# A change to a kernel

A Trainium2 kernel in raw Bass for eight cores. Each change is traced through the code before it is run; then its result is given, and at the end why.

## The inputs

From the reference program:

~~~python
D_MODEL = 1024
BATCH = 4
SEQ = 4096
DEPTH = 1
HEAD_DIM = 64
HEADS_PER_GROUP = D_MODEL // 128
ATT_GROUPS = ((128, 1), (512, 4), (2048, 16))
N_ATT_GROUPS = len(ATT_GROUPS)
N_ATT_HEADS = N_ATT_GROUPS * HEADS_PER_GROUP
ATT_WIDTH = N_ATT_HEADS * HEAD_DIM
ATT_OUT_WIDTH = HEADS_PER_GROUP * HEAD_DIM
ROT_DIM = HEAD_DIM // 4
ROPE_THETA = 500000.0
Q_BLOCK = 128
POOL_WINDOWS = (2, 4, 8, 16)
POOL_GROUPS = len(POOL_WINDOWS)
POOL_GROUP_WIDTH = D_MODEL // 8
POOL_WIDTH = POOL_GROUPS * POOL_GROUP_WIDTH
IN_WIDTH = 3 * ATT_WIDTH + POOL_WIDTH + 2 * D_MODEL
D_FF = -(-8 * D_MODEL // (3 * 256)) * 256
NORM_EPS = 1e-6
kernel_name = "hybrid_dilated_attn_pool_gated_block"
def setup_inputs(seed: int = 0) -> dict:
    key = jax.random.key(seed)
    ks = jax.random.split(key, 16)
    f32 = jnp.float32
    def dense(k, shape, fan_in):
        return jax.random.normal(k, shape, f32) * (fan_in ** -0.5)
    def gain(k, shape):
        return jnp.ones(shape, f32) + 0.02 * jax.random.normal(k, shape, f32)
    return {
        "x": jax.random.normal(ks[0], (BATCH, SEQ, D_MODEL), f32),
        "norm_mix": gain(ks[1], (DEPTH, D_MODEL)),
        "w_in": dense(ks[2], (DEPTH, D_MODEL, IN_WIDTH), D_MODEL),
        "w_pool_group": dense(ks[3], (DEPTH, POOL_GROUPS, POOL_GROUP_WIDTH, POOL_GROUP_WIDTH), POOL_GROUP_WIDTH),
        "pool_scale": gain(ks[4], (DEPTH, POOL_WIDTH)),
        "w_att_branch": dense(ks[5], (DEPTH, ATT_OUT_WIDTH, D_MODEL), ATT_OUT_WIDTH),
        "w_pool_branch": dense(ks[6], (DEPTH, POOL_WIDTH, D_MODEL), POOL_WIDTH),
        "w_out": dense(ks[7], (DEPTH, D_MODEL, D_MODEL), D_MODEL),
        "norm_ffn": gain(ks[8], (DEPTH, D_MODEL)),
        "w_ffn_gate": dense(ks[9], (DEPTH, D_MODEL, D_FF), D_MODEL),
        "w_ffn_up": dense(ks[10], (DEPTH, D_MODEL, D_FF), D_MODEL),
        "w_ffn_down": dense(ks[11], (DEPTH, D_FF, D_MODEL), D_FF),
        "norm_final": gain(ks[12], (D_MODEL,)),
    }
~~~

## The kernel

This version passes the check below. Parts that the changes do not touch are left out, as marked.

~~~python
import numpy as np
import concourse.bass as bass
import concourse.mybir as mybir
from concourse.bass_utils import run_bass_kernel_spmd
from contextlib import ExitStack
F32 = mybir.dt.float32
BF16 = mybir.dt.bfloat16
ALU = mybir.AluOpType
AF = mybir.ActivationFunctionType
D = 1024
S = 4096
NT = 2048
DFF = 2816
NJ = 22
EPS = 1e-6
GROUPS = ((128, 1), (512, 4), (2048, 16))
NBLK = (17, 20, 32)
KT_OFF = (0, 2176, 4736)
VS_OFF = (0, 17 * 192, 37 * 192)
BASE = 16512
NW = 52512
UT_H, UT_O, ATT = 0, 8192, 16384
CST, MSK, ONE = 20480, 20608, 21120
R = 21504
XS, SQ_P0, RS_P0 = 21504, 33792, 37888
A0 = 21248
QK_OFF = (A0, A0 + 2112, A0 + 4416)
V_OFF = (A0 + 7488, A0 + 9120, A0 + 11040)
ACC = A0 + 14112
WP = A0 + 18208
PT = A0 + 21280
RP, RPS, RT1, RT2 = A0 + 22816, A0 + 23584, A0 + 24352, A0 + 25120
TABO = A0 + 25888
NTMP = A0 + 29632
POOLT, MERGED, TMPB = 29696, 33792, 41984
ACTT, RS2 = 8192, 19456
FT, WGU, WD, SQ2, SIL, OST = 29696, 33792, 39936, 46080, 48128, 49152
LQK = (4224, 4608, 6144)
TOFF = (0, 2112, 4416)
class Tok:
    __slots__ = ("sem", "val")
    def __init__(self, sem, val):
        self.sem, self.val = sem, val
class DSem:
    def __init__(self, sem):
        self.sem, self.cnt = sem, 0
class Prog:
    ENGS = ("pe", "act", "dve", "pool", "sp")
    CE = ("pe", "act", "dve")
    def __init__(self, nc, es):
        self.nc, self.es = nc, es
        self.ops = {e: [] for e in self.ENGS}
        self.esem = {e: es.enter_context(nc.semaphore("es_" + e)) for e in self.CE}
        self.ecnt = {e: 0 for e in self.CE}
        self.seen = {e: {} for e in self.ENGS}
        self.nsem = 0
        self.dma_out = []
    def dsem(self):
        self.nsem += 1
        return DSem(self.es.enter_context(self.nc.semaphore(f"ds{self.nsem}")))
    def _waits(self, eng, after):
        waits = []
        for t in after:
# ... lines 64 to 68 left out
            self.seen[eng][k] = t.val
            waits.append((t.sem, t.val))
        return waits
    def op(self, eng, fn, after=()):
        waits = self._waits(eng, after)
        self.ecnt[eng] += 1
        self.ops[eng].append((waits, fn, (self.esem[eng], 1)))
        return Tok(self.esem[eng], self.ecnt[eng])
    def dma(self, q, out, in_, ds, after=()):
        waits = self._waits(q, after)
        ds.cnt += 16
        self.ops[q].append((waits, lambda e: e.dma_start(out=out, in_=in_), (ds.sem, 16)))
        t = Tok(ds.sem, ds.cnt)
        self.dma_out.append(t)
        return t
    def wait(self, eng, after):
        waits = self._waits(eng, after)
        if waits:
            self.ops[eng].append((waits, None, None))
    def barrier(self):
        best = {}
        for t in self.dma_out:
            if id(t.sem) not in best or best[id(t.sem)].val < t.val:
                best[id(t.sem)] = t
        toks = [Tok(self.esem[e], self.ecnt[e]) for e in self.CE if self.ecnt[e] > 0] + list(best.values())
        self.dma_out = []
        for e in self.ENGS:
            self.wait(e, toks)
    def emit(self):
        with self.nc.Block() as block:
            for e, deco in (("pe", block.tensor), ("act", block.scalar), ("dve", block.vector),
                            ("pool", block.gpsimd), ("sp", block.sync)):
                ops = self.ops[e]
                def body(eng, ops=ops):
                    for waits, fn, inc in ops:
                        for s, v in waits:
                            eng.wait_ge(s, v)
                        if fn is not None:
                            ins = fn(eng)
                            if inc is not None:
                                ins.then_inc(inc[0], inc[1])
                deco(body)
def own_dst(ap, d, m):
    if d == 1:
        return ap[:, 512 * m:512 * m + 512]
    w = 512 // d
    return ap.rearrange("p (r i) -> p r i", r=d)[:, :, w * m:w * m + w]
def by_residue(ap, d):
    return ap if d == 1 else ap.rearrange("p (i r) -> p r i", r=d)
def chunk_view(ap, g, m):
    if g == 0:
        return ap[:, 512 * m:512 * m + 512]
    if g == 1:
        return ap[:, m:2048:4]
    return ap.rearrange("p (i r) -> p r i", r=16)[:, 4 * m:4 * m + 4, :]
def chunk_cont(ap, g):
    return ap.rearrange("p (r i) -> p r i", r=4) if g == 2 else ap
def by_residue_dst(ap, d):
    return ap if d == 1 else ap.rearrange("p (r i) -> p r i", r=d)
def build_program():
    nc = bass.Bass("TRN2", target_bir_lowering=False)
    dr = lambda n, s, k="ExternalInput": nc.dram_tensor(n, list(s), F32, kind=k).ap()
    T = dict(
        xT=dr("xT", [D, 4096]), w_in=dr("w_in", [D, 7168]), tab=dr("tab", [128, 7488]), cst=dr("cst", [128, 128]),
        msk=dr("msk", [128, 1024]), wpg=dr("wpg", [128, 512]), wab=dr("wab", [512, D]), wpb=dr("wpb", [512, D]),
        wout=dr("wout", [D, D]), wgu=dr("wgu", [D, 2 * DFF]), wd=dr("wd", [DFF, D]),
        oT=dr("oT", [D, NT], "ExternalOutput"),
        rin=nc.dram_tensor("rin", [2, 32 * 6144], BF16, kind="Internal").ap(),
        rout=nc.dram_tensor("rout", [2, 32 * 6144], BF16, kind="Internal").ap())
    with ExitStack() as es:
        P = Prog(nc, es)
        _body(nc, es, P, T)
        P.emit()
    return nc
def _body(nc, es, P, T):
    xT, w_in, tab, cst, msk, wpg, wab, wpb, wout, wgu, wd, oT, rin, rout = [
        T[k] for k in ("xT", "w_in", "tab", "cst", "msk", "wpg", "wab", "wpb", "wout", "wgu", "wd", "oT", "rin", "rout")]
    nview = [0]
    def at(name, off, n, dt):
        return nc.alloc_sbuf_tensor_at(name, [128, n], dt, offset=BASE + 4 * off)[:, :]
    ps_s = es.enter_context(nc.psum_tensor("ps_s", [128, 1024], F32))
    ps_o = es.enter_context(nc.psum_tensor("ps_o", [128, 1024], F32))
    ps_p = es.enter_context(nc.psum_tensor("ps_p", [128, 2048], F32))
    PSB = [ps_s[:, 0:512], ps_s[:, 512:1024], ps_o[:, 0:512], ps_o[:, 512:1024]] + \
          [ps_p[:, 512 * i:512 * i + 512] for i in range(4)]
    def f32(name, off, n):
        nview[0] += 1
        return at(f"{name}{nview[0]}", off, n, F32)
    def bf(name, off, n):
        nview[0] += 1
        return at(f"{name}{nview[0]}", off, n, BF16)
    def mm(out, lhsT, rhs, start, stop, after=()):
        return P.op("pe", lambda e: e.matmul(out, lhsT=lhsT, rhs=rhs, start=start, stop=stop), after)
    def mmx(out, lhsT, rhs, start, stop, after=()):
        return P.op("pe", lambda e: e.matmul(out, lhsT=lhsT, rhs=rhs, start=start, stop=stop,
                                             skip_group_check=True), after)
    def act(out, in_, func, after=(), **kw):
        return P.op("act", lambda e: e.activation(out=out, in_=in_, func=func, **kw), after)
    def tt(out, in0, in1, op, after=()):
        return P.op("dve", lambda e: e.tensor_tensor(out=out, in0=in0, in1=in1, op=op), after)
    def stt(out, in0, scalar, in1, op0, op1, after=()):
        return P.op("dve", lambda e: e.scalar_tensor_tensor(out=out, in0=in0, scalar=scalar, in1=in1,
                                                            op0=op0, op1=op1), after)
    uth = at("uth", UT_H, 16384, BF16).rearrange("p (c t) -> p c t", c=8)
    uto = at("uto", UT_O, 16384, BF16).rearrange("p (c t) -> p c t", c=8)
    att = at("att", ATT, 8192, BF16).rearrange("p (c t) -> p c t", c=4)
    cstv = at("cst_s", CST, 128, F32)
    mskv = at("msk_s", MSK, 1024, BF16)
    onev = at("one_s", ONE, 128, BF16)
    tabv = at("tab_s", TABO, 7488, BF16)
    wpv = [at(f"wp{i}", WP + 1536 * i, 3072, BF16).rearrange("p (c n) -> p c n", c=8) for i in range(2)]
    t_cst = P.dma("sp", cstv, cst, P.dsem())
    t_msk = P.dma("pool", mskv, msk, P.dsem())
    t_tab = P.dma("pool", tabv, tab, P.dsem())
    t_one = P.op("dve", lambda e: e.memset(onev, 1.0))
    w_inv = w_in.rearrange("(c p) n -> p c n", p=128)
    d_wp = [P.dsem(), P.dsem()]
    t_wp = [P.dma("pool", wpv[u], w_inv[:, :, 384 * u:384 * u + 384], d_wp[u]) for u in range(2)]
    def rms_stats(src_fn, sqv, rsv, psb, after, rs_after=()):
        ts = []
        after = list(after) + [Tok(P.esem["pe"], P.ecnt["pe"])]
        for c in range(8):
            ts.append(act(sqv[:, c, :], src_fn(c), AF.Square, after=after))
        t = None
        for c in range(8):
            t = mm(psb[:], onev, sqv[:, c, :], c == 0, c == 7, after=[ts[c], t_one] + list(after))
        t = act(rsv, psb[:], AF.Ln, after=[t, t_cst] + list(rs_after), scale=1.0 / D, bias=cstv[:, 96:97])
        t = act(rsv, rsv, AF.Exp, after=[t], scale=-0.5)
        return t
    xTv = xT.rearrange("(c p) t -> p c t", p=128)
    xs = [at(f"xs{i}", XS + i * 4096, 4096, F32).rearrange("p (c t) -> p c t", c=8) for i in range(3)]
    sqv2 = [at(f"sq{j}", SQ_P0 + j * 2048, 4096, BF16).rearrange("p (c t) -> p c t", c=8) for j in range(2)]
    rsv2 = [at(f"rs{j}", RS_P0 + 512 * j, 512, F32) for j in range(2)]
    d_x = [P.dsem(), P.dsem(), P.dsem()]
    xs_free = [[], [], []]
    rs_free = [[], []]
    for tg in range(8):
        i = tg % 3
        j = tg % 2
        t_ld = P.dma("sp", xs[i], xTv[:, :, tg * 512:(tg + 1) * 512], d_x[i], after=xs_free[i])
        t_rs = rms_stats(lambda c: xs[i][:, c, :], sqv2[j], rsv2[j], PSB[tg % 2], [t_ld], rs_after=rs_free[j])
        dst = uth if tg < 4 else uto
        col = (tg % 4) * 512
        tl = []
        for c in range(8):
            tl.append(stt(dst[:, c, col:col + 512], xs[i][:, c, :], cstv[:, c:c + 1], rsv2[j],
                          ALU.mult, ALU.mult, after=[t_rs, t_cst]))
        xs_free[i] = [tl[-1]]
        rs_free[j] = [tl[-1]]
    P.barrier()
    qk = [at(f"qk{g}", QK_OFF[g], LQK[g], BF16) for g in range(3)]
    vs = [at(f"v{g}", V_OFF[g], NBLK[g] * 192, BF16).rearrange("p (b k) -> p b k", k=192) for g in range(3)]
    acc = [at(f"acc{e}", ACC + 2048 * e, 2048, F32) for e in range(2)]
    pts = [at(f"pt{i}", PT + 512 * i, 1024, BF16) for i in range(3)]
    rp, rps = at("rp", RP, 1536, BF16), at("rps", RPS, 1536, BF16)
    rt1, rt2 = at("rt1", RT1, 768, F32), at("rt2", RT2, 768, F32)
    ntm = [at(f"ntm{i}", NTMP + 512 * i, 512, F32) for i in range(2)]
    t_ones = None
    for g in range(3):
        t_ones = P.op("dve", lambda e, g=g: e.memset(vs[g][:, :, 64:128], 1.0))
    bank_free = [None] * 4
    nbank = [0]
    slot_free = [None] * 3
    t_v = [None] * 12
    t_rope = [None] * 12
    def take_bank():
        k = nbank[0] % 4
        nbank[0] += 1
        return k, PSB[4 + k]
    def qk_item(u, wcol, src, col, n, dst, d):
        def emit():
            k, ps = take_bank()
            t = None
            for c in range(8):
                t = mm(ps[:, 0:n], wpv[u % 2][:, c, wcol:wcol + 128], src[:, c, col:col + n], c == 0, c == 7,
                       after=[t_wp[u], bank_free[k]])
            bank_free[k] = act(dst, by_residue(ps[:, 0:n], d), AF.Copy, after=[t, slot_free[u % 3]])
        return emit
    def v_item(u, batch):
        g = u % 3
        d = GROUPS[g][1]
        def emit():
            k, ps = take_bank()
            t = None
            for i, (b, src, s0) in enumerate(batch):
                for c in range(8):
                    t = mm(ps[:, i * 128:(i + 1) * 128], src[:, c, s0:s0 + 127 * d + 1:d], wpv[u % 2][:, c, 256:384],
                           c == 0, c == 7, after=[t_wp[u], bank_free[k]])
            nb, b0 = len(batch), batch[0][0]
            outv = vs[g][:, b0:b0 + nb, :].rearrange("p b (h k) -> p b h k", k=64)[:, :, 0:3:2, :]
            inv = ps[:, 0:nb * 128].rearrange("p (b h k) -> p b h k", b=nb, h=2)
            t_v[u] = bank_free[k] = P.op("dve", lambda e: e.tensor_copy(out=outv, in_=inv), [t, slot_free[g]])
        return emit
    d_r = [P.dsem() for _ in range(4)]
    rope_free = [None]
    def rope_gather(u):
        g = u % 3
        n = LQK[g]
        s = rin[u % 2, 0:32 * n]
        rows = s.rearrange("(q x) -> q x", x=n)
        fine = s.rearrange("(p x) -> p x", x=n // 4)
        t_q = Tok(P.esem["act"], P.ecnt["act"])
        for e in range(2):
            t = P.dma("sp", rows[16 * e:16 * e + 16, :], qk[g][64 * e:64 * e + 16, :], d_r[0], after=[t_q])
        t2 = P.dma("sp", rp[:, 0:n // 4], fine, d_r[1], after=[t, rope_free[0]])
        for e in range(2):
            for h in range(2):
                o, i = 64 * e + 32 * h, 64 * e + 32 - 32 * h
                t2 = P.dma("sp", rps[o:o + 32, 0:n // 4], fine[i:i + 32, :], d_r[1])
        return t2
    def rope_turn(u, t_in):
        g = u % 3
        n = LQK[g]
        h = n // 8
        t = None
        for j in range(2):
            c = slice(j * h, j * h + h)
            tc = tabv[:, TOFF[g] + j * h:TOFF[g] + j * h + h]
            tsn = tabv[:, TOFF[g] + n // 4 + j * h:TOFF[g] + n // 4 + j * h + h]
            t1 = tt(rt1[:, 0:h], rp[:, c], tc, ALU.mult, after=[t_in, t_tab, t])
            t2 = tt(rt2[:, 0:h], rps[:, c], tsn, ALU.mult, after=[t])
            t = tt(rp[:, c], rt1[:, 0:h], rt2[:, 0:h], ALU.add, after=[t1, t2])
        s = rout[u % 2, 0:32 * n]
        ts = P.dma("sp", s.rearrange("(p x) -> p x", x=n // 4), rp[:, 0:n // 4], d_r[2], after=[t])
        rows = s.rearrange("(q x) -> q x", x=n)
        for e in range(2):
            t_rope[u] = P.dma("sp", qk[g][64 * e:64 * e + 16, :], rows[16 * e:16 * e + 16, :], d_r[3], after=[ts])
        rope_free[0] = ts
    def unit_items(u):
        g = u % 3
        d = GROUPS[g][1]
        h = 128 * d
        items = []
        for typ in range(2):
            for m in range(4):
                items.append(qk_item(u, 128 * typ, uto, 512 * m, 512, own_dst(qk[g][:, 2048 * typ:2048 * typ + 2048], d, m), d))
        if g == 2:
            for m in range(4):
                items.append(qk_item(u, 128, uth, 512 * m, 512, own_dst(qk[g][:, 4096:6144], d, m), d))
        else:
            items.append(qk_item(u, 128, uth, 2048 - h, h, by_residue_dst(qk[g][:, 4096:4096 + h], d), d))
        nqk = len(items)
        blocks = []
        for b in range(16):
            r, qb = divmod(b, 16 // d)
            blocks.append((b, uto, r + h * qb))
        for r in range(d):
            blocks.append((16 + r, uth, 2048 - h + r))
        for b0 in range(0, len(blocks), 4):
            items.append(v_item(u, blocks[b0:b0 + 4]))
        return items, nqk
    s_free = [None]
    pt_free = [None] * 3
    o_free = [None, None]
    acc_t = [None, None]
    att_done = [None, None]
    nstep = [0]
    pend = []
    nt_free = [None, None]
    def step_blocks(g, s):
        if g == 1:
# ... lines 330 to 337 left out
    def scores(u, s):
        g = u % 3
        i = nstep[0] % 3
        nstep[0] += 1
        t = None
        for q, (b, pb) in enumerate(step_blocks(g, s)):
            for kb, c0 in ((pb, 0), (b, 128)):
                for e in range(2):
                    pr = slice(64 * e, 64 * e + 64)
                    o = 512 * e + 256 * q + c0
                    t = mm(ps_s[:, o:o + 128], qk[g][pr, 2048 + 128 * kb:2048 + 128 * kb + 128],
                           qk[g][pr, 128 * b:128 * b + 128], True, True, after=[t_rope[u], s_free[0]])
        t = act(pts[i], ps_s[:, :], AF.Exp, after=[t, pt_free[i]], scale=0.125)
        s_free[0] = t
        mk = mask_of(g, s)
        for e in range(2):
            pe_ = pts[i][:, 512 * e:512 * e + 512]
            t_m = tt(pe_, pe_, mk, ALU.mult, after=[t, t_msk])
        pend.append((u, s, i, t_m))
    def weighted(item):
        u, s, i, t_m = item
        g = u % 3
        sp = u // 3
        m = s // 2
        tl = None
        for q, (b, pb) in enumerate(step_blocks(g, s)):
            for e in range(2):
                c = 256 * (s % 2) + 128 * q
                o = ps_o[:, 512 * e + c:512 * e + c + 128]
                p0 = 512 * e + 256 * q
                mmx(o, vs[g][:, pb, 64 * e:64 * e + 128], pts[i][:, p0:p0 + 128], s % 2 == 0 and q == 0, False,
                    after=[t_m, t_v[u], t_ones, o_free[e]])
                tl = mmx(o, vs[g][:, b, 64 * e:64 * e + 128], pts[i][:, p0 + 128:p0 + 256], False,
                         s % 2 == 1 and q == 1)
        pt_free[i] = tl
        if s == 7:
            slot_free[g] = tl
        if s % 2 == 0:
            return
        for e in range(2):
            po = ps_o[:, 512 * e:512 * e + 512]
            av = chunk_view(acc[e], g, m)
            if g == 0:
                acc_t[e] = o_free[e] = act(av, po, AF.Copy, after=[tl] + att_done)
            else:
                acc_t[e] = o_free[e] = tt(av, chunk_cont(po, g), av, ALU.add, after=[tl, acc_t[e]])
        if g == 2:
            j = m % 2
            nt = ntm[j]
            den = [acc[0][64:128, :], acc[1][0:64, :]]
            for e in range(2):
                t = act(chunk_cont(nt[64 * e:64 * e + 64, :], 2), chunk_view(den[e], 2, m), AF.Ln,
                        after=[acc_t[e], nt_free[j]])
            t = act(nt, nt, AF.Exp, after=[t], scale=-1.0)
            for e in range(2):
                pr = slice(64 * e, 64 * e + 64)
                att_done[e] = tt(chunk_view(att[pr, sp, :], 2, m), chunk_view(acc[e][pr, :], 2, m),
                                 chunk_cont(nt[pr, :], 2), ALU.mult, after=[t])
            nt_free[j] = att_done[1]
    steps = [(u, s) for u in range(12) for s in range(8)]
    ready = [None] * 12
    later = []
    n_item = 0
    credit = 0.0
    RATE = 96.0 / 183.0
    def do_step():
        u, s = steps.pop(0)
        scores(u, s)
        if len(pend) > 1:
            weighted(pend.pop(0))
    for u in range(12):
        items, nqk = unit_items(u)
        for k, item in enumerate(items):
            item()
            n_item += 1
            if k == nqk - 1:
                t_in = rope_gather(u)
                later.append((n_item + 6, u, t_in))
            if later and n_item >= later[0][0]:
                _, u_, t_ = later.pop(0)
                rope_turn(u_, t_)
                ready[u_] = n_item + 6
            credit = min(credit + RATE, 3.0)
            if credit >= 1.0 and steps and ready[steps[0][0]] is not None and ready[steps[0][0]] <= n_item:
                credit -= 1.0
                do_step()
        if u + 2 < 12:
            t_wp.append(P.dma("pool", wpv[u % 2], w_inv[:, :, 384 * (u + 2):384 * (u + 3)], d_wp[u % 2],
                              after=[Tok(P.esem["pe"], P.ecnt["pe"])]))
    zw = at("zw", WP, 4096, BF16).rearrange("p (c n) -> p c n", c=8)
    wpgv = at("wpgs", WP + 2048, 512, BF16)
    d_b = P.dsem()
    t_pe = Tok(P.esem["pe"], P.ecnt["pe"])
    P.dma("pool", zw, w_inv[:, :, 4608:5120], d_b, after=[t_pe])
    t_zw = t_wpg = P.dma("pool", wpgv, wpg, d_b)
    while later:
        _, u_, t_ = later.pop(0)
        rope_turn(u_, t_)
    while steps:
        do_step()
    while pend:
        weighted(pend.pop(0))
    P.barrier()
    ht = [f32("ht_", UT_H + c * 2048, 2048) if c < 4 else f32("ht_", R + (c - 4) * 2048, 2048) for c in range(8)]
    d_h = P.dsem()
    t_h = [None] * 8
    for c in range(4, 8):
        t_h[c] = P.dma("sp", ht[c], xT[c * 128:(c + 1) * 128, 2048:4096], d_h)
    poolt = bf("poolt_", POOLT, 4 * 2048).rearrange("p (c t) -> p c t", c=4)
    merged = bf("merged_", MERGED, 8 * 2048).rearrange("p (c t) -> p c t", c=8)
    pre = [bf("pre_", WP + 2304 + i * 256, 512) for i in range(4)]
    o = WP + 3328
    zbuf = [[f32("zbuf_", o + (2 * i + k) * 528, 528) for k in range(2)] for i in range(4)]; o += 4224
    ta, tb = f32("ta_", o, 528), f32("ta_", o + 528, 528); o += 1056
# ... lines 452 to 455 left out
    for gz in range(4):
        t = None
        for c in range(8):
            t = mm(PSB[gz][:, 0:16], zw[:, c, gz * 128:(gz + 1) * 128], uth[:, c, 2032:2048], c == 0, c == 7,
                   after=[t_zw])
        halo_tok[gz] = act(zbuf[gz][0][:, 0:16], PSB[gz][:, 0:16], AF.Copy, after=[t])
        psz_free[gz] = halo_tok[gz]
    t_halo = Tok(P.esem["pe"], P.ecnt["pe"])
    for c in range(4):
        t_h[c] = P.dma("sp", ht[c], xT[c * 128:(c + 1) * 128, 2048:4096], d_h, after=[t_halo])
    t_h = [t_h[3]] * 8
    pre_free = [None] * 4
    ppfree = [None] * 4
    zb_free = [[None, None] for _ in range(4)]
    b1_pend = []
    tab_last = [None]
    def b1_pool(item):
        gz, cols, t_p = item
        psp = PSB[4 + gz]
        t_m = mm(psp[:], wpgv[:, gz * 128:(gz + 1) * 128], pre[gz], True, True,
                 after=[t_p, t_wpg, ppfree[gz]])
        pre_free[gz] = t_m
        ppfree[gz] = act(poolt[:, gz, cols], psp[:], AF.Copy, after=[t_m], scale=cstv[:, 24 + gz:25 + gz])
    for tg in range(4):
        cols = slice(tg * 512, tg * 512 + 512)
# ... lines 481 to 543 left out
        for tg in range(4):
# ... lines 545 to 585 left out
    C = dict(gi=0, di=0, oi=0, ofree2=[None] * 4)
    def norm_a(src_fn, after):
        return [act(sq2[:, c, :], src_fn(c), AF.Square, after=after) for c in range(8)]
    def norm_b(ts, psb, rsv):
        t = None
        for c in range(8):
            t = mm(psb[:], onev, sq2[:, c, :], c == 0, c == 7, after=[ts[c], t_one])
        t_ln = act(rsv, psb[:], AF.Ln, after=[t, t_cst], scale=1.0 / D, bias=cstv[:, 96:97])
        t_ex = act(rsv, rsv, AF.Exp, after=[t_ln], scale=-0.5)
        return t, t_ln, t_ex
    def all_toks():
        return [Tok(P.esem[e], P.ecnt[e]) for e in ("pe", "act", "dve")]
    def make_c1(pp, first_after, ft_after):
        st = {}
        def src(tl_):
            tg = 2 * pp + tl_
            return lambda c: ht[c][:, tg * 512:tg * 512 + 512]
        def fin(tl_, t_ex):
            tg = 2 * pp + tl_
            for c in range(8):
                st["t_ft"] = stt(ftv[:, c, tl_ * 512:tl_ * 512 + 512], ht[c][:, tg * 512:tg * 512 + 512],
                                 cstv[:, 8 + c:9 + c], rs2[tl_], ALU.mult, ALU.mult, after=[t_ex] + list(ft_after))
        def s0():
            st["ts"] = norm_a(src(0), first_after() if callable(first_after) else first_after)
        def s1():
            t_mm, t_ln, t_ex = norm_b(st["ts"], PSB[0], rs2[0])
            fin(0, t_ex)
            st["ts"] = norm_a(src(1), [t_mm, Tok(P.esem["dve"], P.ecnt["dve"])])
# ... lines 614 to 617 left out
    def make_c4(pp):
        st = {}
        def src(tl_):
            tg = 2 * pp + tl_
            return lambda c: ht[c][:, tg * 512:tg * 512 + 512]
        def fin(tl_, t_ex):
            tg = 2 * pp + tl_
            cols = slice(tg * 512, tg * 512 + 512)
            for c in range(8):
# ... lines 627 to 631 left out
                out_toks.append(ostfree[k])
        def s0():
            st["ts"] = norm_a(src(0), all_toks())
        def s1():
# ... lines 636 to 723 left out
    steps, st0 = make_c1(0, all_toks, [])
    bfree = [None] * 6
    it = 0
    for tg in range(4):
        cols = slice(tg * 512, tg * 512 + 512)
# ... lines 729 to 749 left out
    fstats = dict(n=0, last=[None, None], pre=t_pre)
    P.wait("act", t_pre)
    c3(1, {}, stats=fstats)
    for tl_ in range(2):
        tg = 2 + tl_
        cols = slice(tg * 512, tg * 512 + 512)
        t_ln = act(rs2[tl_], PSB[tl_][:], AF.Ln, after=[fstats["last"][tl_], t_cst], scale=1.0 / D, bias=cstv[:, 96:97])
# ... lines 757 to 765 left out
            out_toks.append(P.dma("sp", oT[c * 128:(c + 1) * 128, cols], slot, dsem_, after=[t_o]))
    best = {}
    for t_ in out_toks:
        if id(t_.sem) not in best or best[id(t_.sem)].val < t_.val:
            best[id(t_.sem)] = t_
    P.wait("sp", list(best.values()))
_NC_CACHE = {}
def _host_consts(hf):
    f32 = np.float32
    inv_freq = 500000.0 ** (-(np.arange(0, 16, 2, dtype=np.float64)) / 16.0)
    pos = np.concatenate([np.arange(2048) + (hf - 1) * 2048, np.arange(2048) + hf * 2048]).astype(np.float64)
    ang = pos[None, :] * inv_freq[:, None]
    cs, sn = np.cos(ang).astype(f32), np.sin(ang).astype(f32)
    tab = np.zeros((128, 7488), f32)
    for g, (_, d) in enumerate(GROUPS):
        h = 128 * d
        own = 2048 + np.arange(2048).reshape(2048 // d, d).T.reshape(-1)
        halo = 2048 - h + np.arange(h).reshape(128, d).T.reshape(-1)
        cols = np.concatenate([own, own, halo])
        n = len(cols) // 4
        for p in range(128):
            row, quarter = (p // 4) % 16, p % 4
            at = cols[quarter * n:quarter * n + n]
            tab[p, TOFF[g]:TOFF[g] + n] = cs[row % 8][at]
            tab[p, TOFF[g] + n:TOFF[g] + 2 * n] = sn[row % 8][at] * (-1.0 if row < 8 else 1.0)
    k = np.arange(128)[:, None]
    q = np.arange(128)[None, :]
    mprev = (q <= k).astype(f32)
    mdiag = (q >= k).astype(f32)
    msk = np.concatenate([mprev * hf, mdiag, mprev * hf, mdiag, mprev, mdiag, mprev, mdiag], axis=1).astype(f32)
    return tab, msk
def make_in_maps(x, norm_mix, w_in, w_pool_group, pool_scale, w_att_branch, w_pool_branch,
# ... lines 798 to 801 left out
    cols = []
    for sp in range(4):
# ... lines 804 to 808 left out
    cols = np.concatenate(cols)
    w_in_r = np.ascontiguousarray(w_in0[:, cols])
    wg = np.asarray(w_ffn_gate, f32)[0].reshape(D, NJ, 128)
    wu = np.asarray(w_ffn_up, f32)[0].reshape(D, NJ, 128)
    wgu = np.ascontiguousarray(np.stack([wg, wu], axis=2).reshape(D, 2 * DFF))
    wd = np.ascontiguousarray(np.asarray(w_ffn_down, f32)[0])
    wpg = np.ascontiguousarray(np.asarray(w_pool_group, f32)[0].transpose(1, 0, 2).reshape(128, 512))
    wab = np.ascontiguousarray(np.asarray(w_att_branch, f32)[0])
    wpb = np.ascontiguousarray(np.asarray(w_pool_branch, f32)[0])
    wout = np.ascontiguousarray(np.asarray(w_out, f32)[0])
    in_maps = []
    for c in range(8):
        b, hf = c // 2, c % 2
        xT = np.zeros((D, 4096), f32)
        xT[:, 2048:] = x[b, hf * 2048:(hf + 1) * 2048, :].T
        if hf == 1:
            xT[:, :2048] = x[b, 0:2048, :].T
        tab, msk = _host_consts(hf)
        cst = np.zeros((128, 128), f32)
        cst[:, 0:8] = np.asarray(norm_mix, f32)[0].reshape(8, 128).T
        cst[:, 8:16] = np.asarray(norm_ffn, f32)[0].reshape(8, 128).T
        cst[:, 16:24] = np.asarray(norm_final, f32).reshape(8, 128).T
        cst[:, 24:28] = np.asarray(pool_scale, f32)[0].reshape(4, 128).T
        cst[:, 96] = EPS
        for gz in range(4):
            w = 2 ** (gz + 1)
            posj = hf * 2048 + np.arange(16)
            cnt = np.minimum(posj + 1, w).astype(f32)
            cst[:, 28 + gz * 16:28 + gz * 16 + 16] = (f32(1.0) / cnt)[None, :]
        in_maps.append({"xT": xT, "w_in": w_in_r, "tab": tab, "cst": cst, "msk": msk,
                        "wpg": wpg, "wab": wab, "wpb": wpb, "wout": wout, "wgu": wgu, "wd": wd})
    return in_maps
def kernel(x, norm_mix, w_in, w_pool_group, pool_scale, w_att_branch, w_pool_branch,
           w_out, norm_ffn, w_ffn_gate, w_ffn_up, w_ffn_down, norm_final):
    f32 = np.float32
    in_maps = make_in_maps(x, norm_mix, w_in, w_pool_group, pool_scale, w_att_branch, w_pool_branch,
                           w_out, norm_ffn, w_ffn_gate, w_ffn_up, w_ffn_down, norm_final)
    if "nc" not in _NC_CACHE:
        _NC_CACHE["nc"] = build_program()
    res = run_bass_kernel_spmd(_NC_CACHE["nc"], in_maps, core_ids=list(range(8)))
    out = np.empty((4, S, D), f32)
    for c in range(8):
        b, hf = c // 2, c % 2
        out[b, hf * 2048:(hf + 1) * 2048, :] = res.results[c]["oT"].T
    return out
~~~

## The check

Each version is built for the chip and then run in the instruction-level simulator with its race detector on. The run must end, and the outputs must be finite and agree with the reference within bounds. A version can fail by a data race, a semaphore race, a deadlock, NaN or inf, wrong values, a read of memory that it has not written, or a refusal by the build. The simulator fills memory that was never written with NaN and refuses most reads of bytes that still belong to an earlier tile.

## Change 1, to the kernel above

~~~diff
--- before.py
+++ after.py
@@ -15,28 +15,28 @@
 EPS = 1e-6
 GROUPS = ((128, 1), (512, 4), (2048, 16))
 NBLK = (17, 20, 32)
-KT_OFF = (0, 2176, 4736)
-VS_OFF = (0, 17 * 192, 37 * 192)
 BASE = 16512
 NW = 52512
 UT_H, UT_O, ATT = 0, 8192, 16384
 CST, MSK, ONE = 20480, 20608, 21120
 R = 21504
-XS, SQ_P0, RS_P0 = 21504, 33792, 37888
 A0 = 21248
-QK_OFF = (A0, A0 + 2112, A0 + 4416)
-V_OFF = (A0 + 7488, A0 + 9120, A0 + 11040)
+QK_OFF = (A0, A0 + 3744, A0 + 7968)
+V_OFF = (A0 + 2112, A0 + 6048, A0 + 11040)
 ACC = A0 + 14112
 WP = A0 + 18208
 PT = A0 + 21280
-RP, RPS, RT1, RT2 = A0 + 22816, A0 + 23584, A0 + 24352, A0 + 25120
-TABO = A0 + 25888
-NTMP = A0 + 29632
+RP, RPS, RT1, RT2 = A0 + 22816, A0 + 23584, A0 + 24352, A0 + 24736
+TABO = A0 + 25120
+NTMP = A0 + 28864
+WP2 = A0 + 29888
 POOLT, MERGED, TMPB = 29696, 33792, 41984
 ACTT, RS2 = 8192, 19456
 FT, WGU, WD, SQ2, SIL, OST = 29696, 33792, 39936, 46080, 48128, 49152
 LQK = (4224, 4608, 6144)
 TOFF = (0, 2112, 4416)
+PIECES = ((1536, 512), (2048, 512), (2560, 512), (3072, 512), (3584, 512),
+          (0, 256), (256, 256), (512, 256), (768, 256), (1024, 256), (1280, 256))
 class Tok:
     __slots__ = ("sem", "val")
     def __init__(self, sem, val):
@@ -129,7 +129,7 @@
     nc = bass.Bass("TRN2", target_bir_lowering=False)
     dr = lambda n, s, k="ExternalInput": nc.dram_tensor(n, list(s), F32, kind=k).ap()
     T = dict(
-        xT=dr("xT", [D, 4096]), w_in=dr("w_in", [D, 7168]), tab=dr("tab", [128, 7488]), cst=dr("cst", [128, 128]),
+        x=dr("x", [128, 8 * 4096]), w_in=dr("w_in", [D, 7168]), tab=dr("tab", [128, 7488]), cst=dr("cst", [128, 128]),
         msk=dr("msk", [128, 1024]), wpg=dr("wpg", [128, 512]), wab=dr("wab", [512, D]), wpb=dr("wpb", [512, D]),
         wout=dr("wout", [D, D]), wgu=dr("wgu", [D, 2 * DFF]), wd=dr("wd", [DFF, D]),
         oT=dr("oT", [D, NT], "ExternalOutput"),
@@ -141,8 +141,8 @@
         P.emit()
     return nc
 def _body(nc, es, P, T):
-    xT, w_in, tab, cst, msk, wpg, wab, wpb, wout, wgu, wd, oT, rin, rout = [
-        T[k] for k in ("xT", "w_in", "tab", "cst", "msk", "wpg", "wab", "wpb", "wout", "wgu", "wd", "oT", "rin", "rout")]
+    x, w_in, tab, cst, msk, wpg, wab, wpb, wout, wgu, wd, oT, rin, rout = [
+        T[k] for k in ("x", "w_in", "tab", "cst", "msk", "wpg", "wab", "wpb", "wout", "wgu", "wd", "oT", "rin", "rout")]
     nview = [0]
     def at(name, off, n, dt):
         return nc.alloc_sbuf_tensor_at(name, [128, n], dt, offset=BASE + 4 * off)[:, :]
@@ -176,75 +176,82 @@
     mskv = at("msk_s", MSK, 1024, BF16)
     onev = at("one_s", ONE, 128, BF16)
     tabv = at("tab_s", TABO, 7488, BF16)
-    wpv = [at(f"wp{i}", WP + 1536 * i, 3072, BF16).rearrange("p (c n) -> p c n", c=8) for i in range(2)]
+    wpv = [at(f"wp{i}", o, 3072, BF16).rearrange("p (c n) -> p c n", c=8) for i, o in enumerate((WP, WP + 1536, WP2))]
     t_cst = P.dma("sp", cstv, cst, P.dsem())
     t_msk = P.dma("pool", mskv, msk, P.dsem())
-    t_tab = P.dma("pool", tabv, tab, P.dsem())
     t_one = P.op("dve", lambda e: e.memset(onev, 1.0))
     w_inv = w_in.rearrange("(c p) n -> p c n", p=128)
-    d_wp = [P.dsem(), P.dsem()]
+    d_wp = [P.dsem() for _ in range(3)]
+    d_tab = [P.dsem() for _ in range(3)]
     t_wp = [P.dma("pool", wpv[u], w_inv[:, :, 384 * u:384 * u + 384], d_wp[u]) for u in range(2)]
-    def rms_stats(src_fn, sqv, rsv, psb, after, rs_after=()):
-        ts = []
-        after = list(after) + [Tok(P.esem["pe"], P.ecnt["pe"])]
-        for c in range(8):
-            ts.append(act(sqv[:, c, :], src_fn(c), AF.Square, after=after))
+    def load_tab(g, after):
+        c = slice(TOFF[g], TOFF[g] + LQK[g] // 2)
+        return P.dma("pool", tabv[:, c], tab[:, c], d_tab[g], after=after)
+    bank_free = [None] * 4
+    nbank = [0]
+    def take_bank():
+        k = nbank[0] % 4
+        nbank[0] += 1
+        return k, PSB[4 + k]
+    xbuf = [at("xs0", ATT, 4096, F32), at("xs1", ACC, 4096, F32), at("xs2", QK_OFF[2], 4096, F32)]
+    where = [(0, 0), (1, 0), (2, 0), (0, 0), (1, 0)] + [(0, 2048 * (i % 2)) for i in range(6)]
+    after_piece = [None, None, None, 0, 1, 3, 3, 5, 6, 7, 8]
+    rsv = [at(f"rs{j}", NTMP + 512 * j, 512, F32) for j in range(2)]
+    d_x = [P.dsem() for _ in PIECES]
+    t_u = [None] * len(PIECES)
+    t_uc = [[None] * 8 for _ in PIECES]
+    piece = []
+    for i, (t0, n) in enumerate(PIECES):
+        b, o = where[i]
+        piece.append(xbuf[b][:, o:o + 8 * n].rearrange("p (c t) -> p c t", c=8))
+    def load_piece(i):
+        t0, n = PIECES[i]
+        o = 8 * sum(k for _, k in PIECES[:i])
+        free = [t_u[after_piece[i]]] if after_piece[i] is not None else []
+        return P.dma("sp" if i < 5 else "pool", piece[i], x[:, o:o + 8 * n].rearrange("p (c t) -> p c t", c=8),
+                     d_x[i], after=free)
+    def u_of(i):
+        t0, n = PIECES[i]
+        return uth[:, :, t0:t0 + n] if t0 < 2048 else uto[:, :, t0 - 2048:t0 - 2048 + n]
+    def squares(i, t_ld):
+        return [act(u_of(i)[:, c, :], piece[i][:, c, :], AF.Square, after=[t_ld]) for c in range(8)]
+    def normalize(i, ts):
+        n = PIECES[i][1]
+        k, ps = take_bank()
         t = None
         for c in range(8):
-            t = mm(psb[:], onev, sqv[:, c, :], c == 0, c == 7, after=[ts[c], t_one] + list(after))
-        t = act(rsv, psb[:], AF.Ln, after=[t, t_cst] + list(rs_after), scale=1.0 / D, bias=cstv[:, 96:97])
-        t = act(rsv, rsv, AF.Exp, after=[t], scale=-0.5)
-        return t
-    xTv = xT.rearrange("(c p) t -> p c t", p=128)
-    xs = [at(f"xs{i}", XS + i * 4096, 4096, F32).rearrange("p (c t) -> p c t", c=8) for i in range(3)]
-    sqv2 = [at(f"sq{j}", SQ_P0 + j * 2048, 4096, BF16).rearrange("p (c t) -> p c t", c=8) for j in range(2)]
-    rsv2 = [at(f"rs{j}", RS_P0 + 512 * j, 512, F32) for j in range(2)]
-    d_x = [P.dsem(), P.dsem(), P.dsem()]
-    xs_free = [[], [], []]
-    rs_free = [[], []]
-    for tg in range(8):
-        i = tg % 3
-        j = tg % 2
-        t_ld = P.dma("sp", xs[i], xTv[:, :, tg * 512:(tg + 1) * 512], d_x[i], after=xs_free[i])
-        t_rs = rms_stats(lambda c: xs[i][:, c, :], sqv2[j], rsv2[j], PSB[tg % 2], [t_ld], rs_after=rs_free[j])
-        dst = uth if tg < 4 else uto
-        col = (tg % 4) * 512
-        tl = []
+            t = mm(ps[:, 0:n], onev, u_of(i)[:, c, :], c == 0, c == 7, after=[ts[c], t_one, bank_free[k]])
+        r = rsv[i % 2][:, 0:n]
+        t_ln = act(r, ps[:, 0:n], AF.Ln, after=[t, t_cst, t_u[i - 2] if i > 1 else None], scale=1.0 / D,
+                   bias=cstv[:, 96:97])
+        bank_free[k] = t_ln
+        t = act(r, r, AF.Exp, after=[t_ln], scale=-0.5)
         for c in range(8):
-            tl.append(stt(dst[:, c, col:col + 512], xs[i][:, c, :], cstv[:, c:c + 1], rsv2[j],
-                          ALU.mult, ALU.mult, after=[t_rs, t_cst]))
-        xs_free[i] = [tl[-1]]
-        rs_free[j] = [tl[-1]]
-    P.barrier()
+            t_uc[i][c] = t_u[i] = stt(u_of(i)[:, c, :], piece[i][:, c, :], cstv[:, c:c + 1], r, ALU.mult, ALU.mult,
+                                      after=[t])
     qk = [at(f"qk{g}", QK_OFF[g], LQK[g], BF16) for g in range(3)]
     vs = [at(f"v{g}", V_OFF[g], NBLK[g] * 192, BF16).rearrange("p (b k) -> p b k", k=192) for g in range(3)]
     acc = [at(f"acc{e}", ACC + 2048 * e, 2048, F32) for e in range(2)]
     pts = [at(f"pt{i}", PT + 512 * i, 1024, BF16) for i in range(3)]
     rp, rps = at("rp", RP, 1536, BF16), at("rps", RPS, 1536, BF16)
-    rt1, rt2 = at("rt1", RT1, 768, F32), at("rt2", RT2, 768, F32)
+    rt1, rt2 = at("rt1", RT1, 384, F32), at("rt2", RT2, 384, F32)
     ntm = [at(f"ntm{i}", NTMP + 512 * i, 512, F32) for i in range(2)]
-    t_ones = None
-    for g in range(3):
-        t_ones = P.op("dve", lambda e, g=g: e.memset(vs[g][:, :, 64:128], 1.0))
-    bank_free = [None] * 4
-    nbank = [0]
+    t_ones = [None] * 3
+    def ones_of(g, after=()):
+        t_ones[g] = P.op("dve", lambda e: e.memset(vs[g][:, :, 64:128], 1.0), after)
     slot_free = [None] * 3
     t_v = [None] * 12
     t_rope = [None] * 12
-    def take_bank():
-        k = nbank[0] % 4
-        nbank[0] += 1
-        return k, PSB[4 + k]
-    def qk_item(u, wcol, src, col, n, dst, d):
+    def qk_item(u, wcol, src, col, n, dst, d, i_src=None):
         def emit():
             k, ps = take_bank()
             t = None
             for c in range(8):
-                t = mm(ps[:, 0:n], wpv[u % 2][:, c, wcol:wcol + 128], src[:, c, col:col + n], c == 0, c == 7,
-                       after=[t_wp[u], bank_free[k]])
+                t = mm(ps[:, 0:n], wpv[u % 3][:, c, wcol:wcol + 128], src[:, c, col:col + n], c == 0, c == 7,
+                       after=[t_wp[u], bank_free[k], t_uc[i_src][c] if i_src is not None else None])
             bank_free[k] = act(dst, by_residue(ps[:, 0:n], d), AF.Copy, after=[t, slot_free[u % 3]])
         return emit
-    def v_item(u, batch):
+    def v_item(u, batch, i_src=None):
         g = u % 3
         d = GROUPS[g][1]
         def emit():
@@ -252,10 +259,11 @@
             t = None
             for i, (b, src, s0) in enumerate(batch):
                 for c in range(8):
-                    t = mm(ps[:, i * 128:(i + 1) * 128], src[:, c, s0:s0 + 127 * d + 1:d], wpv[u % 2][:, c, 256:384],
-                           c == 0, c == 7, after=[t_wp[u], bank_free[k]])
+                    t = mm(ps[:, i * 128:(i + 1) * 128], src[:, c, s0:s0 + 127 * d + 1:d], wpv[u % 3][:, c, 256:384],
+                           c == 0, c == 7, after=[t_wp[u], bank_free[k], t_uc[i_src][c] if i_src is not None else None])
             nb, b0 = len(batch), batch[0][0]
-            outv = vs[g][:, b0:b0 + nb, :].rearrange("p b (h k) -> p b h k", k=64)[:, :, 0:3:2, :]
+            by = batch[1][0] - b0 if nb > 1 else 1
+            outv = vs[g][:, b0:b0 + by * (nb - 1) + 1:by, :].rearrange("p b (h k) -> p b h k", k=64)[:, :, 0:3:2, :]
             inv = ps[:, 0:nb * 128].rearrange("p (b h k) -> p b h k", b=nb, h=2)
             t_v[u] = bank_free[k] = P.op("dve", lambda e: e.tensor_copy(out=outv, in_=inv), [t, slot_free[g]])
         return emit
@@ -279,13 +287,13 @@
     def rope_turn(u, t_in):
         g = u % 3
         n = LQK[g]
-        h = n // 8
+        h = n // 16
         t = None
-        for j in range(2):
+        for j in range(4):
             c = slice(j * h, j * h + h)
             tc = tabv[:, TOFF[g] + j * h:TOFF[g] + j * h + h]
             tsn = tabv[:, TOFF[g] + n // 4 + j * h:TOFF[g] + n // 4 + j * h + h]
-            t1 = tt(rt1[:, 0:h], rp[:, c], tc, ALU.mult, after=[t_in, t_tab, t])
+            t1 = tt(rt1[:, 0:h], rp[:, c], tc, ALU.mult, after=[t_in, t_tab[g], t])
             t2 = tt(rt2[:, 0:h], rps[:, c], tsn, ALU.mult, after=[t])
             t = tt(rp[:, c], rt1[:, 0:h], rt2[:, 0:h], ALU.add, after=[t1, t2])
         s = rout[u % 2, 0:32 * n]
@@ -294,34 +302,40 @@
         for e in range(2):
             t_rope[u] = P.dma("sp", qk[g][64 * e:64 * e + 16, :], rows[16 * e:16 * e + 16, :], d_r[3], after=[ts])
         rope_free[0] = ts
-    def unit_items(u):
+    def v_blocks(g):
+        d = GROUPS[g][1]
+        blocks = []
+        for b in range(16):
+            r, qb = divmod(b, 16 // d)
+            blocks.append((b, uto, r + 128 * d * qb))
+        for r in range(d):
+            blocks.append((16 + r, uth, 2048 - 128 * d + r))
+        return blocks
+    def own_item(u, typ, m, i_src=None):
+        g = u % 3
+        d = GROUPS[g][1]
+        return qk_item(u, 128 * typ, uto, 512 * m, 512, own_dst(qk[g][:, 2048 * typ:2048 * typ + 2048], d, m), d, i_src)
+    def halo_item(u, m=0, i_src=None):
         g = u % 3
         d = GROUPS[g][1]
         h = 128 * d
-        items = []
-        for typ in range(2):
-            for m in range(4):
-                items.append(qk_item(u, 128 * typ, uto, 512 * m, 512, own_dst(qk[g][:, 2048 * typ:2048 * typ + 2048], d, m), d))
         if g == 2:
-            for m in range(4):
-                items.append(qk_item(u, 128, uth, 512 * m, 512, own_dst(qk[g][:, 4096:6144], d, m), d))
-        else:
-            items.append(qk_item(u, 128, uth, 2048 - h, h, by_residue_dst(qk[g][:, 4096:4096 + h], d), d))
+            return qk_item(u, 128, uth, 512 * m, 512, own_dst(qk[g][:, 4096:6144], d, m), d, i_src)
+        return qk_item(u, 128, uth, 2048 - h, h, by_residue_dst(qk[g][:, 4096:4096 + h], d), d, i_src)
+    def unit_items(u):
+        g = u % 3
+        items = [own_item(u, typ, m) for typ in range(2) for m in range(4)]
+        items += [halo_item(u, m) for m in range(4 if g == 2 else 1)]
         nqk = len(items)
-        blocks = []
-        for b in range(16):
-            r, qb = divmod(b, 16 // d)
-            blocks.append((b, uto, r + h * qb))
-        for r in range(d):
-            blocks.append((16 + r, uth, 2048 - h + r))
-        for b0 in range(0, len(blocks), 4):
-            items.append(v_item(u, blocks[b0:b0 + 4]))
+        blocks = v_blocks(g)
+        items += [v_item(u, blocks[b0:b0 + 4]) for b0 in range(0, len(blocks), 4)]
         return items, nqk
     s_free = [None]
     pt_free = [None] * 3
     o_free = [None, None]
     acc_t = [None, None]
-    att_done = [None, None]
+    att_done = [None] * 4
+    norm_q = []
     nstep = [0]
     pend = []
     nt_free = [None, None]
@@ -366,7 +380,7 @@
                 o = ps_o[:, 512 * e + c:512 * e + c + 128]
                 p0 = 512 * e + 256 * q
                 mmx(o, vs[g][:, pb, 64 * e:64 * e + 128], pts[i][:, p0:p0 + 128], s % 2 == 0 and q == 0, False,
-                    after=[t_m, t_v[u], t_ones, o_free[e]])
+                    after=[t_m, t_v[u], t_ones[g], o_free[e]])
                 tl = mmx(o, vs[g][:, b, 64 * e:64 * e + 128], pts[i][:, p0 + 128:p0 + 256], False,
                          s % 2 == 1 and q == 1)
         pt_free[i] = tl
@@ -378,71 +392,139 @@
             po = ps_o[:, 512 * e:512 * e + 512]
             av = chunk_view(acc[e], g, m)
             if g == 0:
-                acc_t[e] = o_free[e] = act(av, po, AF.Copy, after=[tl] + att_done)
+                acc_t[e] = o_free[e] = act(av, po, AF.Copy, after=[tl, att_done[m]])
             else:
                 acc_t[e] = o_free[e] = tt(av, chunk_cont(po, g), av, ALU.add, after=[tl, acc_t[e]])
-        if g == 2:
-            j = m % 2
-            nt = ntm[j]
-            den = [acc[0][64:128, :], acc[1][0:64, :]]
-            for e in range(2):
-                t = act(chunk_cont(nt[64 * e:64 * e + 64, :], 2), chunk_view(den[e], 2, m), AF.Ln,
-                        after=[acc_t[e], nt_free[j]])
-            t = act(nt, nt, AF.Exp, after=[t], scale=-1.0)
-            for e in range(2):
-                pr = slice(64 * e, 64 * e + 64)
-                att_done[e] = tt(chunk_view(att[pr, sp, :], 2, m), chunk_view(acc[e][pr, :], 2, m),
-                                 chunk_cont(nt[pr, :], 2), ALU.mult, after=[t])
-            nt_free[j] = att_done[1]
+        if u % 3 == 2 and m == 3:
+            for c in range(4):
+                norm_q.append((sp, c))
+    def finish(sp, c):
+        j = c % 2
+        nt = ntm[j]
+        cols = slice(512 * c, 512 * c + 512)
+        den = [acc[0][64:128, cols], acc[1][0:64, cols]]
+        t = None
+        for e in range(2):
+            t = act(nt[64 * e:64 * e + 64, :], den[e], AF.Ln, after=[acc_t[0], acc_t[1], nt_free[j]])
+        t = act(nt, nt, AF.Exp, after=[t], scale=-1.0)
+        for e in range(2):
+            pr = slice(64 * e, 64 * e + 64)
+            att_done[c] = tt(att[pr, sp, cols], acc[e][pr, cols], nt[pr, :], ALU.mult, after=[t])
+        nt_free[j] = att_done[c]
     steps = [(u, s) for u in range(12) for s in range(8)]
     ready = [None] * 12
-    later = []
-    n_item = 0
-    credit = 0.0
-    RATE = 96.0 / 183.0
+    turns = []
+    n_item = [0]
+    credit = [0.0]
+    RATE = 0.66
     def do_step():
         u, s = steps.pop(0)
         scores(u, s)
         if len(pend) > 1:
             weighted(pend.pop(0))
-    for u in range(12):
+        if norm_q:
+            finish(*norm_q.pop(0))
+    def turn_next():
+        u, t_in = turns.pop(0)[1:]
+        rope_turn(u, t_in)
+        ready[u] = n_item[0] + 9
+    def run(item, u_done=None):
+        item()
+        n_item[0] += 1
+        if u_done is not None:
+            turns.append((n_item[0] + 5, u_done, rope_gather(u_done)))
+        if turns and n_item[0] >= turns[0][0]:
+            turn_next()
+        credit[0] = min(credit[0] + RATE, 1.5)
+        if credit[0] >= 1.0 and steps and ready[steps[0][0]] is not None and ready[steps[0][0]] <= n_item[0]:
+            credit[0] -= 1.0
+            do_step()
+    def load_wp(u):
+        t_wp.append(P.dma("pool", wpv[u % 3], w_inv[:, :, 384 * u:384 * u + 384], d_wp[u % 3],
+                          after=[Tok(P.esem["pe"], P.ecnt["pe"])] if u > 2 else []))
+    ones_of(0)
+    ones_of(1)
+    t_ld = [load_piece(i) for i in range(3)]
+    b0, b1, b2 = v_blocks(0), v_blocks(1), v_blocks(2)
+    normalize(0, squares(0, t_ld[0]))
+    t_ld.append(load_piece(3))
+    todo = [halo_item(1, 0, 0), halo_item(0, 0, 0), v_item(1, b1[16:20], 0), v_item(0, b0[16:17], 0)]
+    for i in range(1, 5):
+        for item in todo[:2]:
+            run(item)
+        sq = squares(i, t_ld[i])
+        for item in todo[2:4]:
+            run(item)
+        normalize(i, sq)
+        if i == 1:
+            t_ld.append(load_piece(4))
+            load_wp(2)
+        if i == 2:
+            ones_of(2, [t_u[2]])
+            t_tab = [load_tab(0, [t_ld[4]])]
+        if i == 3:
+            t_ld.append(load_piece(5))
+            t_tab.append(load_tab(1, []))
+            t_ld.append(load_piece(6))
+        for item in todo[4:]:
+            run(item)
+        m = i - 1
+        todo = [own_item(0, 0, m, i), own_item(0, 1, m, i), own_item(1, 0, m, i), own_item(1, 1, m, i),
+                v_item(0, b0[4 * m:4 * m + 4], i), v_item(1, b1[m:16:4], i)]
+    run(todo[0])
+    run(todo[1], 0)
+    sq = squares(5, t_ld[5])
+    run(todo[2])
+    run(todo[3])
+    normalize(5, sq)
+    t_ld.append(load_piece(7))
+    t_tab.append(load_tab(2, []))
+    run(todo[4])
+    run(todo[5])
+    load_wp(3)
+    load_wp(4)
+    turn_next()
+    turns.append((n_item[0] + 5, 1, rope_gather(1)))
+    far = [own_item(2, typ, m) for typ in range(2) for m in range(4)] + [halo_item(2, 3)]
+    far += [v_item(2, b2[k:k + 4]) for k in range(0, 16, 4)]
+    far += [halo_item(2, m, 6 + 2 * m) for m in range(3)]
+    for k, item in enumerate(far):
+        run(item, 2 if k == len(far) - 1 else None)
+        if k % 2 == 0 and k < 10:
+            i = 6 + k // 2
+            normalize(i, squares(i, t_ld[i]))
+            if i + 2 < len(PIECES):
+                t_ld.append(load_piece(i + 2))
+    for k in range(16, 32, 4):
+        run(v_item(2, b2[k:k + 4]))
+    load_wp(5)
+    for u in range(3, 12):
         items, nqk = unit_items(u)
         for k, item in enumerate(items):
-            item()
-            n_item += 1
-            if k == nqk - 1:
-                t_in = rope_gather(u)
-                later.append((n_item + 6, u, t_in))
-            if later and n_item >= later[0][0]:
-                _, u_, t_ = later.pop(0)
-                rope_turn(u_, t_)
-                ready[u_] = n_item + 6
-            credit = min(credit + RATE, 3.0)
-            if credit >= 1.0 and steps and ready[steps[0][0]] is not None and ready[steps[0][0]] <= n_item:
-                credit -= 1.0
-                do_step()
-        if u + 2 < 12:
-            t_wp.append(P.dma("pool", wpv[u % 2], w_inv[:, :, 384 * (u + 2):384 * (u + 3)], d_wp[u % 2],
-                              after=[Tok(P.esem["pe"], P.ecnt["pe"])]))
+            run(item, u if k == nqk - 1 else None)
+        if u + 3 < 12:
+            load_wp(u + 3)
     zw = at("zw", WP, 4096, BF16).rearrange("p (c n) -> p c n", c=8)
     wpgv = at("wpgs", WP + 2048, 512, BF16)
     d_b = P.dsem()
     t_pe = Tok(P.esem["pe"], P.ecnt["pe"])
     P.dma("pool", zw, w_inv[:, :, 4608:5120], d_b, after=[t_pe])
     t_zw = t_wpg = P.dma("pool", wpgv, wpg, d_b)
-    while later:
-        _, u_, t_ = later.pop(0)
-        rope_turn(u_, t_)
+    while turns:
+        turn_next()
     while steps:
         do_step()
     while pend:
         weighted(pend.pop(0))
+    while norm_q:
+        finish(*norm_q.pop(0))
     P.barrier()
     ht = [f32("ht_", UT_H + c * 2048, 2048) if c < 4 else f32("ht_", R + (c - 4) * 2048, 2048) for c in range(8)]
     d_h = P.dsem()
+    x_own = x[:, 4096:20480].rearrange("p (m c t) -> p m c t", m=4, c=8)
     t_h = [None] * 8
     for c in range(4, 8):
-        t_h[c] = P.dma("sp", ht[c], xT[c * 128:(c + 1) * 128, 2048:4096], d_h)
+        t_h[c] = P.dma("sp", ht[c].rearrange("p (m t) -> p m t", m=4), x_own[:, :, c, :], d_h)
     poolt = bf("poolt_", POOLT, 4 * 2048).rearrange("p (c t) -> p c t", c=4)
     merged = bf("merged_", MERGED, 8 * 2048).rearrange("p (c t) -> p c t", c=8)
     pre = [bf("pre_", WP + 2304 + i * 256, 512) for i in range(4)]
@@ -462,7 +544,7 @@
         psz_free[gz] = halo_tok[gz]
     t_halo = Tok(P.esem["pe"], P.ecnt["pe"])
     for c in range(4):
-        t_h[c] = P.dma("sp", ht[c], xT[c * 128:(c + 1) * 128, 2048:4096], d_h, after=[t_halo])
+        t_h[c] = P.dma("sp", ht[c].rearrange("p (m t) -> p m t", m=4), x_own[:, :, c, :], d_h, after=[t_halo])
     t_h = [t_h[3]] * 8
     pre_free = [None] * 4
     ppfree = [None] * 4
@@ -823,6 +905,8 @@
         xT[:, 2048:] = x[b, hf * 2048:(hf + 1) * 2048, :].T
         if hf == 1:
             xT[:, :2048] = x[b, 0:2048, :].T
+        xc = xT.reshape(8, 128, 4096).transpose(1, 0, 2)
+        xp = np.concatenate([xc[:, :, t0:t0 + n].reshape(128, 8 * n) for t0, n in PIECES], axis=1)
         tab, msk = _host_consts(hf)
         cst = np.zeros((128, 128), f32)
         cst[:, 0:8] = np.asarray(norm_mix, f32)[0].reshape(8, 128).T
@@ -835,7 +919,7 @@
             posj = hf * 2048 + np.arange(16)
             cnt = np.minimum(posj + 1, w).astype(f32)
             cst[:, 28 + gz * 16:28 + gz * 16 + 16] = (f32(1.0) / cnt)[None, :]
-        in_maps.append({"xT": xT, "w_in": w_in_r, "tab": tab, "cst": cst, "msk": msk,
+        in_maps.append({"x": xp, "w_in": w_in_r, "tab": tab, "cst": cst, "msk": msk,
                         "wpg": wpg, "wab": wab, "wpb": wpb, "wout": wout, "wgu": wgu, "wd": wd})
     return in_maps
 def kernel(x, norm_mix, w_in, w_pool_group, pool_scale, w_att_branch, w_pool_branch,
~~~

### Trace

1. Hunks in order.
- Constants: `QK_OFF`, `V_OFF` interleaved per group, `RT1/RT2` halved, `TABO`, `NTMP` moved, `WP2`, `PIECES` new.
- DRAM input `x` [128, 32768] replaces `xT`.
- `wpv` gets three slots, with `d_wp` x3 and `d_tab` x3. The prologue loop and its `P.barrier()` are removed. `xbuf` aliases `ATT`, `ACC`, `QK_OFF[2]`; `rsv` aliases `NTMP`; squares go into `uth/uto`; `normalize` uses `take_bank`.
- `t_ones` per group; `qk_item`, `v_item` gain `i_src`; `outv` strided.
- `rope_turn`: four chunks, `t_tab[g]`.
- `unit_items` split.
- `att_done` x4, `norm_q`, `finish`.
- New schedule for units 0 to 2.
- `ht` loads from `x_own`; host packs `xp`.

2. Left out: `_waits` (token filtering), `step_blocks`, `mask_of`, later phases; nothing below rests on them.

3. Space. `WP2` = 21248+29888 = 51136 words, plus 1536 = 52672, above `NW` = 52512. End byte: 16512 + 4·52672 = 227200. The Trainium skill, "SBUF — State Buffer", gives 224 KiB = 229376 bytes per partition, so 2176 remain. `NW` is used in no printed line. `TABO` ends at A0+28864 = `NTMP`, which ends at A0+29888 = `WP2`. In words from A0: qk0 0..2112, v0 ..3744, qk1 ..6048, v1 ..7968, qk2 ..11040, v2 ..14112. All disjoint.

4. Aliases. `xs2` covers A0+7968..12064: qk2 and the first 1024 words of v2. Only piece 2 uses it. `ones_of(2, [t_u[2]])` follows on DVE. qk2 copies on ACT follow `squares(2)` and the `stt` reads of piece 2, since `normalize(4)`'s Ln waits `t_u[2]` before any `far` item. `xs1` (`ACC`) holds pieces 1 and 4; piece 4 waits `t_u[1]`. The first `acc` copy waits `tl`, whose PE predecessors waited `t_uc[4][c]` up to c=7. `xs0`: piece 3 after `t_u[0]`; 5 and 6 after `t_u[3]` in halves 0 and 2048; 7 after 5, 8 after 6, 9 after 7, 10 after 8. Each load is traced after its predecessor's `normalize`, so the token exists. `att` and `ntm` are first written in `finish`, after PE waited `t_uc[10]`, and `t_uc[10][7]` is later on DVE than the last read of both `rsv`. Closed by `halo_item(2, 2, 10)`.

5. `normalize`. Matmul c waits `ts[c]`; the `stt` overwrite of `u_of(i)` waits Exp, which waits Ln, which waits the last matmul and `t_cst`. The rewrite of `rsv[i % 2]` waits `t_u[i - 2]`. Chain complete.

6. Readers of `uth/uto`. Piece 0 is `uth` 1536..2048, read by the four first `todo` items with `i_src` 0. Piece i=m+1 is `uto` 512m... For g=1, `b1[m:16:4]` has b = m, m+4, m+8, m+12, so r = 0..3, qb = m, start r+512m, last 512m+3+508: inside the piece; `by` = 4 matches. `halo_item(2, m, 6+2m)` reads 512m..512m+512, pieces 5+2m and 6+2m. It waits only `t_uc[6+2m][c]`, but the DVE counter there exceeds all of piece 5+2m. `normalize(6..10)` are traced at k = 0, 2, 4, 6, 8, before k = 13..15. `x_own` = columns 4096..20480 = pieces 1 to 4, layout (m c t). Correct.

7. Item count. `todo` gives 4 items at i=1, then 6 each: `n_item` = 22 after the loop. Item 24 traces `rope_gather(0)`, due at 29. At 28, `turn_next()` turns unit 0, `ready[0]` = 37, then `rope_gather(1)`, due 33, `ready[1]` = 42. `far` is items 29..44; `rope_gather(2)` at 44; halo V items 45..48; unit 3 starts at 49, where unit 2 is turned, `ready[2]` = 58. Every turn precedes the next gather, so `rope_free` and the `d_r` counts stay sequential. `t_tab[g]` exists at each turn. `t_wp` is appended in order 2, 3, 4, 5, and each reload waits the PE count after the slot's last reader.

8. Steps. At 37 credit is 1.5, step, 0.5; 38: 1.16, step, 0.16; 39: 0.82; 40: 1.48, step, 0.48; 41: 1.14, step, 0.14; 42: 0.80; 43: 1.46, step; 44: 1.12, step; 45: 0.78; 46: 1.44, step; 47: 1.10, step (0,7), 0.10; 48: 0.76; 49: 1.42, step (1,0).

9. Is `slot_free[0]` set before unit 3 overwrites qk0? `scores(0,7)` is traced at 47, but `weighted` lags by one: `weighted(0,7)`, with `if s == 7: slot_free[g] = tl`, is traced in the `do_step` of item 49. `run` calls `item()` first. So item 49, `own_item(3, 0, 0)`, emits `act(dst, ..., AF.Copy, after=[t, slot_free[0]])` with `slot_free[0]` still None. It writes `qk[0][:, 0:512]`.

10. Earlier accessors of those bytes. PE `scores(0, s)`: all traced before item 49's matmuls, and `t` is later on PE; the Trainium skill, "TensorE: Matmul & The Clock Gate", states matmuls complete in order. The rope write-back: PE waited `t_rope[0]` in `scores`. The gather read precedes it through `ts`. So the missing token is covered by `t`. Later items see `slot_free[0]` set; v0 copies at 58 onward wait it. Closed.

11. Unit 4. Steps (1,1..7): 50 (1.08), 52, 53, 55, 56, 58, 59, credit after 59 is 0.02. (2,0) at 61 traces `weighted(1,7)`. Unit 3 has 9+5 = 14 items, 49..62; unit 4 starts at 63. Closed by `slot_free[1]`. Unit 4 has 14 items, 63..76. Unit 2 steps: 61 leaves 0.34, 62 gives about 1.00 (step, or one later by rounding); the other six end by about 72, and (3,0), ready at 57+5+9 = 71, falls by 74. Unit 5 starts at 77. Closed.

12. Later units. Unit 5 is 77..96 (gather 88, ready 102); unit 3 steps run about 73..84, `ready[4]` = 71+14 = 85, unit 4 steps 85..96. Unit 6 starts 97, `slot_free[0]` set at about 85. From 85 with credit near 1.16 or 1.5, (4,7) lands at 95 or 96; (5,0) at 102 traces `weighted(4,7)`; unit 7 starts at 111. The period of 48 items repeats: unit 6 ready 119, unit 8 starts 125; `weighted(5,7)` is traced at 119. Closed.

13. `finish` against the next `acc` overwrite. `weighted(2,7)` is traced in step (3,0) and queues four entries; finish c=0..3 fall in steps (3,0)..(3,3). The g=0 copy of chunk m comes in `weighted(3, 2m+1)`, in step (3, 2m+2): m=0 at (3,2), m=1 at (3,4). `att_done[m]` is then current. `acc_t` hazard: finish(c=2) in step (3,2) waits the new copy's token, an earlier ACT op; the adds of unit 2 were awaited by finish(0). Columns differ. The g=0 copy's Ln readers precede through Exp and `att_done`. Natural column order holds in `acc` and `att`, as `chunk_view` scattered both. `tt` inputs `acc[e][pr]`, `nt[pr]` share partitions.

14. DVE neighbours. The g=1 add waits `acc_t[e]`, last copy of unit 0. In `rope_turn`, h = 264, 288, 384 ≤ 384, and 4h = n/4. `t2` at j=0 has no wait of its own but follows `t1`'s wait on the same queue. `rt1` of a new turn: `t_in` follows `rope_free[0]`, which follows the last add. The v2 own-block copies write columns 0:64 and 128:192 over `xs2`, after matmuls that waited later `t_uc` counts. `rin[u % 2]` rewrite for unit u+2: SP earlier waited `t` of turn u+1, downstream of the reads.

15. Deadlock. Pool waits: `t_ld[4]`, `t_u[3]`, `t_u[5]`, PE counts, all traced earlier than the waiter; tokens only point backwards in trace order, so no cycle forms. Each piece and table third has its own semaphore.

16. Weighing. No fault followed to a failure. The riskiest new access is item 49's copy into `qk[0]` without `slot_free[0]`, closed by `after=[t, ...]` on PE order; next is the 227200-byte end of `WP2`, above `NW` but below 229376. Residual risks are a race, then a space refusal. The forecast is a pass.

Verdict before the run: it passes the check (chance of passing: 66 in 100).

### Result

The version passed the check. It also gave the right result on a Trainium2 chip.

## Why change 1 passed

A near version read memory that it had not written, or went out of bounds:

~~~text
RuntimeError: Attempt to read data for sbuf tensor v1_62 (id: 25) accessed memory that's partially uninitialized
~~~

From that version to this one:

~~~diff
--- before.py
+++ after.py
@@ -263,5 +263,6 @@
                            c == 0, c == 7, after=[t_wp[u], bank_free[k], t_uc[i_src][c] if i_src is not None else None])
             nb, b0 = len(batch), batch[0][0]
-            outv = vs[g][:, b0:b0 + nb, :].rearrange("p b (h k) -> p b h k", k=64)[:, :, 0:3:2, :]
+            by = batch[1][0] - b0 if nb > 1 else 1
+            outv = vs[g][:, b0:b0 + by * (nb - 1) + 1:by, :].rearrange("p b (h k) -> p b h k", k=64)[:, :, 0:3:2, :]
             inv = ps[:, 0:nb * 128].rearrange("p (b h k) -> p b h k", b=nb, h=2)
             t_v[u] = bank_free[k] = P.op("dve", lambda e: e.tensor_copy(out=outv, in_=inv), [t, slot_free[g]])
~~~

The place most easily broken is the V copy of unit 1. The new schedule passes `v_item(1, b1[m:16:4], i)`, a batch of blocks m, m+4, m+8, m+12, because those four read piece m+1. The rule comes from the code: the block index written in `vs[g]` must equal the `b` of each batch entry, and every block must be written before `weighted` reads it.

`by = batch[1][0] - b0` is 4 there, so `b0:b0 + by * (nb - 1) + 1:by` is m:m+13:4, and m = 0..3 covers blocks 0 to 15. `b1[16:20]` and the batches of `unit_items` get `by` = 1.

The near version wrote `vs[g][:, b0:b0 + nb, :]`, blocks m..m+3, so only 0 to 6. Blocks 7 to 15 had only columns 64:128, from `ones_of(1)`; columns 0:64 and 128:192 stayed unwritten. A read of `vs[g][:, b, 64 * e:64 * e + 128]` spans both kinds, which fits "partially uninitialized" on `v1_62`. The reader is likely an `mmx` in `weighted` for unit 1; the message names no instruction. The passing kernel had the contiguous line too, protected by `blocks[b0:b0 + 4]`, always consecutive. On a chip the near version would likely give wrong values (not run).

The trace in hindsight. Step 6 decided it: "`by` = 4 matches". It did not count the blocks covered, and step 16 ranked item 49's copy as riskiest instead.

False: step 12, "credit near 1.16 or 1.5" at item 85. Recounted, it is 1.02 or 1.04, by the rounding at 62; (4,7) lands at 96, within the stated range, so the closure stands.

Step 15's list of Pool waits omits `t_u[6]`, `t_u[7]`, `t_u[8]`; these also point backwards. Steps 9 and 14 rest on the left-out `_waits` accepting None tokens, so step 2's "nothing below rests on them" is false as well.

The result settles both doubts: `WP2` ending at byte 227200 builds, and the copy into `qk[0]` without `slot_free[0]` raised no race.

To carry over. When a change regroups blocks into batches with a stride, as `b1[m:16:4]` does, check that the destination slice of the PSUM copy uses the same stride. List the destination blocks over all batches to see that every block later read is written.
